# A change to a kernel

A Trainium2 kernel in raw Bass. Each change is traced through the code before it is run; then its result is given, and at the end why.

## The inputs

From the reference program:

~~~python
D_MODEL = 2048
BATCH = 1
SEQ = 256
DEPTH = 1
MOBA_HEADS = 8
MOBA_HEAD_DIM = 128
MOBA_WIDTH = MOBA_HEADS * MOBA_HEAD_DIM
MOBA_BLOCK = 256
MOBA_TOPK = 3
MOBA_Q_CHUNK = 64
PARTIAL_ROPE_DIM = MOBA_HEAD_DIM // 4
MLA_HEADS = 8
MLA_NOPE_DIM = 128
MLA_ROPE_DIM = 64
MLA_V_DIM = 128
MLA_Q_RANK = 512
MLA_KV_RANK = 256
MLA_WIDTH = MLA_HEADS * MLA_V_DIM
MLA_Q_BLOCK = 128
ROPE_THETA = 500000.0
D_FF = -(-8 * D_MODEL // (3 * 256)) * 256
EPS = 1e-6
N_BRANCHES = 2
IN_SIZES = (MOBA_WIDTH, MOBA_WIDTH, MOBA_WIDTH, MLA_Q_RANK, MLA_KV_RANK, MLA_ROPE_DIM, N_BRANCHES * D_MODEL)
IN_COLS = sum(IN_SIZES)
N_MIXERS = 4
HEAD_DIM = 64
N_HEADS = D_MODEL // HEAD_DIM
N_KV_HEADS = N_HEADS // 4
GQA_GROUP = N_HEADS // N_KV_HEADS
WINDOW = 128
Q_BLOCK = 128
DIFF_HEADS = D_MODEL // (2 * HEAD_DIM)
DIFF_V_DIM = 2 * HEAD_DIM
HGRN_HEAD_DIM = 128
HGRN_HEADS = D_MODEL // HGRN_HEAD_DIM
HGRN_CHUNK = 64
IDX_HEADS = 16
IDX_DIM = 64
TOPK_MAX = 256
D_FF_2 = 5632
CONV_WIDTH = 3
def setup_inputs(seed=0):
    out = dict(first_inputs(seed))
    for name, value in second_inputs(seed + 1).items():
        if name != "x":
            out[name + "_2"] = value
    return out
def setup_inputs(seed=0):
    import zlib
    import numpy as np
    out = dict(_drawn_inputs(seed))
    spreads = {}
    factors = {'attn_norm': 4.994, 'q_norm': 8.0, 'kv_norm': 7.242, 'swa_sinks_2': 3.174, 'ffn_norm': 8.0}
    for name, (base, spread) in spreads.items():
        noise = np.random.default_rng([zlib.crc32(name.encode()), seed]).standard_normal(out[name].shape)
        drawn = base * np.exp(spread * noise) if base else spread * noise
        out[name] = __import__('jax').numpy.asarray(drawn.astype(out[name].dtype))
    for name, factor in factors.items():
        out[name] = (out[name] * factor).astype(out[name].dtype)
    return out
~~~

## The kernel

This version passes the check below. Parts that the changes do not touch are left out, as marked.

~~~python
import math
from contextlib import ExitStack
import numpy as np
import concourse.bass as bass
from concourse import mybir
F32 = mybir.dt.float32
F32R = mybir.dt.float32r
BF16 = mybir.dt.bfloat16
I32 = mybir.dt.int32
ALU = mybir.AluOpType
ACT = mybir.ActivationFunctionType
AX = mybir.AxisListType.X
P = 128
D = 2048
S = 256
KT = D // P
FF = 5632
NF = FF // 512
FT = FF // P
EPS = 1e-6
NEG = -1.0e30
RAW = 4
RING = 3
MAGIC = 12582912.0
TWO_PI = 2 * math.pi
SUMS = (0, 1)
PLAIN = (2, 3, 4, 5, 6, 7)
QKV, G1, UQ, UKV, G2, BR, OUT, FFN = 16, 64, 96, 104, 108, 140, 172, 204
DN, IN2, PART, POST, REST, FF2, DN2, END = 380, 468, 516, 524, 540, 548, 724, 812
SQ = (8, 10, 12, 20, 28, 36, 44, 52, 60)
SQ_WIDTH = (D, 512, 256, D, D, D, D, D, D)
def weight_chunks():
    rows = []
    def product(stage, weight, cols, kt, k_from=0, groups=None):
        for g in groups or range(len(cols)):
            c, n = cols[g]
            for k in range(k_from, kt, 2):
                rows.append((stage, g, k, min(2, kt - k), n, weight, c))
# ... lines 39 to 51 left out
    def network(st, f, p):
        rows.append((st, f, 2 * p, 2, 512, "w_" + st, 512 * f))
    def sums(f):
        return [(st, f, p) for p in SUMS for st in ("gate", "up")]
# ... lines 56 to 73 left out
    for k0, k1 in ((0, 8), (8, 12), (12, 14), (14, 16)):
        product("post", "swa_w_out_2", n4, k1, k0, [0, 1])
    product("rest", "swa_w_out_2", n4, KT, 8, [2, 3])
    vals = [(FF + c, n) for c, n in nf]
    for f in range(NF):
# ... lines 79 to 83 left out
def network_chunks(chunks):
    return {(row[0], row[1], row[2] // 2): t for t, row in enumerate(chunks) if row[0] in ("gate", "up")}
def weight_steps(chunks):
    at = network_chunks(chunks)
    rows = [("w", t) for t in range(FFN)]
    for f in range(NF):
        gate = [("w", at["gate", f, p]) for p in PLAIN]
        a, b = (at["gate", f, p] for p in SUMS)
        rows += gate[:2] + [("C", a), ("C", b), gate[2], ("D", a), ("B", a), ("B", b), gate[3], ("E", a), gate[4],
                            ("A", a)] + gate[5:]
        rows += [("w", at["up", f, p]) for p in PLAIN]
    return rows + [("w", t) for t in range(DN, END)]
def ring_slots(work):
    slot, before, used = [], [], {}
    for u, (_, t) in enumerate(work):
        z = min(range(RING + 1 if FFN <= t < DN else RING), key=lambda x: used.get(x, x - 100))
        slot.append(z)
        before.append(used.get(z))
        used[z] = u
    return slot, before
def raw_slots(chunks):
    slot, before, load, used, loads = [], [], [], {}, {}
    for t in range(END):
        if FFN <= t < DN:
# ... lines 108 to 110 left out
            else:
                z = min((4, 5, 6), key=lambda x: used.get(x, x - 100))
        else:
            z = min(range(RAW), key=lambda x: used.get(x, x - 100))
        slot.append(z)
        before.append(used.get(z))
        used[z] = t
        loads[z] = loads.get(z, 0) + 1
        load.append(loads[z])
    return slot, before, load
EMPTIED_BY = {"c": "AA", "qkv": "AA", "g": "AV", "uq": "AV", "ukv": "AV", "a": "VV", "b": "VV", "out": "VV",
              "gate": "VV", "up": "VV", "dn": "VV", "in2": "AA", "part": "AA", "post": "VV", "rest": "VV",
              "dn2": "VV"}
def groups_of(chunks):
    first, last, order = {}, {}, []
    for t, row in enumerate(chunks):
        g = row[:2]
        if g not in first:
            first[g] = t
            order.append(g)
        last[g] = t
    banks, before, rank, users = {}, {}, {}, {}
    counts = {"A": 0, "V": 0}
    wide = 0
    for n, g in enumerate(order):
# ... lines 136 to 139 left out
        banks[g] = (2 * g[1], 2 * g[1] + 1) if g[0] == "dn2" else ((0, 1) if n % 2 == 0 else (2, 3))
        before[g] = users.get(banks[g])
        users[banks[g]] = g
    for g in sorted(before, key=lambda z: last[z]):
        for half in (1, 0) if g[0] == "up" else (0, 1):
            by = "V" if g[0] == "in2" and g[1] in (0, 2) else EMPTIED_BY[g[0]][half]
            counts[by] += 1
            rank[g + (half,)] = (by, counts[by])
    return first, last, order, banks, before, rank
def side_steps(chunks):
    at = [[] for _ in range(END + 1)]
    def put(t, *step):
        at[t].append(step)
# ... lines 153 to 242 left out
    for c, (t0, t1) in enumerate(((484, 487), (500, 503), (508, 512), (516, 521))):
        for b in range(2):
            put(t0 + 1 + b, "qtr", 2 * c + b)
            put(t0 + 2 + b, "qcp", 2 * c + b)
        stages = ("pscore", "psoft", "pexp", "pprob", "pscale", "pptr", "ppcp", "ppv", "py", "pz")
        for e in range(4):
            for j, name in enumerate(stages):
# ... lines 250 to 267 left out
SIDE_BANKS = {"bias": 1, "ctr": 1, "krtr": 1, "qktr": 1, "score": 1, "ptr": 1, "pv": 1, "uqtr": 1, "mktr": 1, "mtr": 1,
              "Ttr": 1, "htr": 1, "ktr": 1, "qtr": 1, "pscore": 2, "pptr": 2, "ppv": 1, "busy": 1, "row": 1}
def side_banks(steps):
    bank, before, last, n = {}, {}, {}, 0
    for t in range(END):
        for name, i in steps[t]:
            if name not in SIDE_BANKS or (name == "row" and i != 1) or (name == "bias" and i != 0):
                continue
            for b in range(SIDE_BANKS[name]):
                use = (name, i, b)
                bank[use] = 4 + n % 4
                before[use] = last.get(bank[use])
                last[bank[use]] = use
                n += 1
    return bank, before, last
def pieces(v, n):
    out = []
    for _ in range(n):
        e = math.floor(math.log2(abs(v)))
        q = 2.0 ** (e - 11)
        p = math.floor(v / q) * q
        out.append(p)
        v -= p
    return out
class Seat:
    def __init__(self, eng):
        self.eng, self.seen = eng, {}
    def wait_ge(self, sem, value):
        assert value > 0
        if value > self.seen.get(sem.name, 0):
            self.seen[sem.name] = value
            self.eng.wait_ge(sem, value)
def build(nc, A):
    ctx = ExitStack()
    with ctx:
        def sb(name, shape, dt=F32):
            return ctx.enter_context(nc.sbuf_tensor(name, shape, dt))
        def region(name, floats):
            sb(name, [P, floats])
            return nc.sbuf_base - 4 * floats
        def at(name, reg, off, shape, dt=F32):
            return nc.alloc_sbuf_tensor_at(name, [P] + shape, dt, offset=reg + 4 * off)
        def sems(names):
            return [ctx.enter_context(nc.semaphore("s_" + n)) for n in names.split()]
# ... lines 312 to 314 left out
        X = sb("X", [P, 2, D])
# ... lines 316 to 321 left out
        TT = at("TT", rT, 0, [KT, 2, S], F32R)
        Th, Tl = TT[:, :, 0, :], TT[:, :, 1, :]
        G = at("G", rH, 0, [4, 2, 2, 512])
        MT = at("MT", rH, 0, [4, 2, 4, S], F32R)
        XT = at("XT", rH, 8192, [KT, S])
        YF = at("YF", rH, 8192, [16, S])
        CTh = at("CTh", rH, 12288, [6, S], F32R)
        CTl = at("CTl", rH, 13824, [6, S], F32R)
        QT = at("QT", rH, 15360, [8, S])
        KTt = at("KTt", rH, 17408, [8, S])
        V = at("V", rH, 19456, [2, 1024])
        QR = at("QR", rH, 21504, [4, S])
        KR = at("KR", rW, 2304, [2, S])
        S1 = at("S1", rW, 0, [4, 384])
        PT1 = at("PT1", rW, 1536, [2, 384])
        HF = at("HF", rH, 0, [FT, S])
        EX = at("EX", rH, 11264, [2, 2, 4, P], F32R)
        TS = at("TS", rH, 13312, [2, 4, 512])
        RX = at("RX", rH, 17408, [3, 1024])
        WX = at("WX", rH, 20480, [2, 1024], F32R)
        FH = at("FH", rH, 11264, [6, 2, 2, S], F32R)
        XS = at("XS", rN, 0, [2, 2, 512])
        ST = at("ST", rN, 0, [4, 512])
        Hh = at("Hh", rH, 0, [FT, S], F32R)
        Hl = at("Hl", rH, 11264, [FT, S], F32R)
        SG = at("SG", rW, 0, [2, 512])
        HID = at("HID", rW, 1024, [2, 2, 512])
        U = at("U", rW, 0, [4, 258])
        SG2 = at("SG2", rW, 1032, [4, S])
        C = at("C", rW, 2056, [3, S])
        KH = at("KH", rH, 0, [8, S], F32R)
        KL = at("KL", rH, 2048, [8, S], F32R)
        MG = at("MG", rH, 0, [2, D])
        VV = at("VV", rH, 4096, [2, 8, 2, 64], F32R)
        QP = at("QP", rH, 6144, [4, 2, S], F32R)
        YH = at("YH", rH, 8192, [16, S], F32R)
        YL = at("YL", rH, 12288, [16, S], F32R)
        BT = at("BT", rH, 16384, [2, 8, S])
        S2a = at("S2a", rH, 20480, [2, 768])
        S2b = at("S2b", rW, 0, [2, 768])
        PH = at("PH", rW, 1536, [2, 768], F32R)
        PL = [at("PL0", rR, 0, [768], F32R), at("PL1", rC, 0, [768], F32R)]
        YS = at("YS", rH, 22016, [2, S])
        PR = at("PR", rT, 6144, [2, 2, 512])
        MG2 = at("MG2", rT, 0, [2, D])
        NAT = at("NAT", rN, 0, [2, 1024])
        GB = at("GB", rN, 0, [D])
# ... lines 369 to 371 left out
        CS = at("CS", rC, 384, [2, 96])
        SN = at("SN", rC, 576, [2, 96])
        GT = sb("GT", [P, 118])
        GFN = sb("GFN", [P, 16])
        CW = sb("CW", [P, 3, 88])
        SK = sb("SK", [P, 32])
        SS = sb("SS", [P, 9, 8])
        MEAN = sb("MEAN", [P, 9, 2])
        RS = sb("RS", [P, 10, 2])
        MHALF = sb("MHALF", [P, 2])
        PF = sb("PF", [P, 2])
        AS = sb("AS", [P, 6, 16])
        JK = sb("JK", [P, 512], BF16)
        RA = at("RA", rR, 0, [2, P])
        RB = at("RB", rR, 256, [2, P])
        RP = at("RP", rR, 512, [2, P])
        PI = sb("PI", [P, 2], I32)
# ... lines 389 to 392 left out
        R = RP[:, :, :].rearrange("p t s -> p (t s)")
        rs_x, rs_q, rs_kv, rs_2, rs_3, rs_4, rs_5, rs_6, rs_7, rs_34 = (RS[:, i, :] for i in range(10))
        bank = [ctx.enter_context(nc.psum_tensor(f"bank{i}", [P, 512], F32)) for i in range(8)]
        lines = nc.dram_tensor("bias_lines", [32, 384], F32)
# ... lines 397 to 407 left out
        s_ropep, s_rope, s_krdup = sems("ropep rope krdup")
        s_thi, s_T, s_Ttr = sems("thi T Ttr")
        s_ctr, s_chi, s_C, s_kz, s_krtr, s_kr = sems("ctr chi C kz krtr kr")
        s_qktr, s_qk, s_uqtr, s_uq, s_mktr, s_mk = sems("qktr qk uqtr uq mktr mk")
# ... lines 412 to 418 left out
        s_psc, s_pbias, s_psink, s_pneg, s_pexp, s_psum, s_prcp, s_ppv = sems(
            "psc pbias psink pneg pexp psum prcp ppv")
        s_pprobV, s_pprobA, s_pptr, s_pptA, s_pptV, s_yt, s_ys, s_yhi2, s_Y2 = sems(
            "pprobV pprobA pptr pptA pptV yt ys yhi2 Y2")
# ... lines 423 to 429 left out
        step_of = {(kind, t): u for u, (kind, t) in enumerate(work)}
        upto = [0] + [step_of["w", t] + 1 if ("w", t) in step_of else None for t in range(END)]
        stands = {u: t for u, (kind, t) in enumerate(work) if kind in "wC"}
        def last_reader(t):
            if ("w", t) in step_of:
                return step_of["w", t]
            return step_of["D", first_sums[chunks[t][1]]]
        def raw_at(t):
            z = rslot[t]
            return raw[:, z, :] if z < RAW else RX[:, z - RAW, :]
        def two(z):
            return z.rearrange("p (b n) -> p b n", b=2)
        def hi_at(u):
            return whi[:, slot[u], :] if slot[u] < RING else WX[:, 0, :]
        def lo_at(u):
            return wlo[:, slot[u], :] if slot[u] < RING else WX[:, 1, :]
        def whole(u):
            kind, t = work[u]
            if kind == "A":
                return TS[:, :, 0, :]
            if kind == "E":
                return TS[:, :, 1, :]
            if kind == "B":
                return TS[:, SUMS.index(chunks[t][2] // 2), 2:4, :]
            if kind == "D":
                return raw[:, 1:4:2, 512:1024]
            return raw_at(t)[:, 0:chunks[t][3] * chunks[t][4]]
        def parted(z, src):
            return two(z) if len(src.shape) == 3 else z[:, 0:src.shape[-1]]
        def ahead(u, c):
            return c < len(work) and c <= u + RING and (slot_before[c] is None or slot_before[c] < u)
        first, last, order, banks, bank_before, emptied = groups_of(chunks)
        steps = side_steps(chunks)
        assert not any(steps[t] for t in range(END) if t not in stands.values())
        num = network_chunks(chunks)
        first_sums = [num["gate", f, SUMS[0]] for f in range(NF)]
        side_bank, side_before, side_last = side_banks(steps)
        group_no = {g: n for n, g in enumerate(z for z in order if z[0] not in ("gate2", "val2"))}
        main_no = {g: n for n, g in enumerate(sorted(bank_before, key=lambda z: last[z]))}
        wide_no = {g: n for n, g in enumerate(z for z in order if z[0] in ("gate2", "val2"))}
        w = {n: A[n].rearrange("l (k p) n -> (l p) k n", p=P) for n in sorted({row[5] for row in chunks})}
        empties = [[] for _ in range(END + 1)]
        for g in order:
            late = {"ukv": 0, "post": 0}.get(g[0], 1)
            if g == ("in2", 0):
                late = 2
            if g == ("c", 0):
                late = 7
            if g == ("rest", 3):
                late = 0
            if g[0] not in ("gate2", "val2"):
                empties[last[g] + late].append(g)
        def halves(z):
            return z.rearrange("p (t n) -> p t n", t=2)
        def emptied_at(g, half):
            by, value = emptied[g + (half,)]
            return (s_emptyA if by == "A" else s_emptyV), value
# ... lines 487 to 525 left out
        def bt_view(c, e, n):
            base = BT[:, c % 2, 2 * e:2 * e + 2, 0:n]
            pat = [list(z) for z in base.ap]
            pat[-1] = [-1, n]
            return bass.AP(base.tensor, base.offset + n - 1, pat)
        def nat_of(i):
            return NAT[:, i % 2, :]
        def ukv_nat(i):
            return halves(NAT[:, i // 2, 512 * (i % 2):512 * (i % 2) + 512])
        def y_parts(h):
            return (CTh[:, h, :], CTl[:, h, :]) if h < 6 else (Th[:, h, :], Tl[:, h, :])
        def sync_program(eng):
            sp = Seat(eng)
            def fetch(t):
                _, _, k0, a, n, name, c = chunks[t]
                if raw_before[t] is not None:
                    sp.wait_ge(s_lo, last_reader(raw_before[t]) + 1)
                out = raw_at(t)[:, 0:a * n].rearrange("p (a n) -> p a n", a=a)
                eng.dma_start(out, w[name][:, k0:k0 + a, c:c + n]).then_inc(l_raw[rslot[t]], 16)
            def fetch_xt(j):
                eng.dma_start(XT[:, 2 * j:2 * j + 2, :], A["x_t"][:, 2 * j:2 * j + 2, :]).then_inc(l_xt[j], 16)
            x_v = A["x"].rearrange("b (t p) d -> p (b t) d", p=P)
            def fetch_x(c):
                eng.dma_start(X[:, :, 512 * c:512 * c + 512], x_v[:, :, 512 * c:512 * c + 512]).then_inc(l_x[c], 16)
# ... lines 550 to 575 left out
            def row_rstd(r):
                if r:
                    po.wait_ge(s_rs, r)
                po.wait_ge(s_mean, r + 1)
                eng.tensor_tensor(RS[:, r, :], MEAN[:, r, :], MHALF[:, :], ALU.pow).then_inc(s_rs, 1)
            def load_bias(c):
                src = bass.AP(lines, 8 * c * 384, [[1, P], [384, 8], [1, S]])
                eng.dma_start(BT[:, c % 2, :, :], src).then_inc((l_bt0, l_bt1)[c % 2], 16)
# ... lines 584 to 633 left out
        def scalar_program(eng):
            ac = Seat(eng)
            def copy(out, src, scale=1.0):
                return eng.activation(out, src, ACT.Copy, scale=scale)
            squares = [0]
            def square(src, r, col):
                if squares[0]:
                    ac.wait_ge(s_sq, squares[0])
                squares[0] += 1
                eng.activation(JK[:, 0:src.shape[-1]], src, ACT.Square,
                               accum_out=SS[:, r, col:col + 1]).then_inc(s_sq, 1)
            def cast(u):
                kind, t = work[u]
                f, second = chunks[t][1], chunks[t][2] // 2 == SUMS[1]
                if kind in "AE":
                    ac.wait_ge(s_add, 6 * f + 4)
                elif kind == "B":
                    ac.wait_ge(s_add, 6 * f + (6 if second else 3))
                elif kind == "D":
                    for p in SUMS:
                        ac.wait_ge(l_raw[rslot[num["up", f, p]]], 16 * raw_load[num["up", f, p]])
                else:
                    ac.wait_ge(l_raw[rslot[t]], 16 * raw_load[t])
                if slot_before[u] is not None:
                    ac.wait_ge(s_mm, slot_before[u] + 1)
                src = whole(u)
                if u == 0:
                    n = chunks[0][4]
                    eng.copy(hi_at(0)[:, 0:n], src[:, 0:n]).then_inc(s_cast0, 1)
                    eng.copy(hi_at(0)[:, n:2 * n], src[:, n:2 * n]).then_inc(s_cast, 1)
                    return
                eng.copy(parted(hi_at(u), src), src).then_inc(s_cast, 1)
            def first_T(j):
                ac.wait_ge(l_xt[j], 16)
                ac.wait_ge(l_gains, 16)
                for k in (2 * j, 2 * j + 1):
                    copy(Th[:, k, :], XT[:, k, :], GT[:, k:k + 1]).then_inc(s_thi, 1)
            def empty(g):
                st, i = g
                b = [bank[z] for z in banks[g]]
                if st not in ("post", "rest", "dn2"):
                    ac.wait_ge(s_mm, upto[last[g] + 1])
                if st == "c":
                    n = (512, 320)[i]
# ... lines 678 to 744 left out
                elif st in ("post", "dn2"):
                    for t in range(2):
                        if t == 0:
                            ac.wait_ge(s_half, main_no[g] + 1)
                        else:
                            ac.wait_ge(s_mm, upto[last[g] + 1])
                        square(b[t][:, :], 6 if st == "post" else 8, 4 * t + i)
                elif st == "rest":
                    for t in range(2):
                        ac.wait_ge(*emptied_at(g, t))
                        square(PR[:, i - 2, t, :], 6, 4 * t + i)
            def side(name, i, t):
                if name == "trig":
                    if i == 4:
# ... lines 759 to 824 left out
                elif name == "Tsp":
# ... lines 826 to 832 left out
                    for z in range(2):
                        k = 2 * (i % 8) + z
                        if 8 <= i < 16:
                            ac.wait_ge(s_gfn, 1)
                        copy(Th[:, k, :], b[:, z * S:(z + 1) * S], gain[:, g0 + k:g0 + k + 1]).then_inc(s_thi, 1)
                    if i in SUMS:
                        e = SUMS.index(i)
# ... lines 840 to 884 left out
                elif name == "qcp":
# ... lines 886 to 890 left out
                    for z in range(2):
                        h = slice(64 * z, 64 * z + 64)
                        copy(QP[h, 2 * b2:2 * b2 + 2, z, :], b[h]).then_inc(s_qhi, 1)
                elif name == "pexp":
                    s, a = pair_scores(i), AS[:, i % 6, :]
                    ac.wait_ge(s_pneg, i + 1)
# ... lines 897 to 900 left out
                    eng.activation(a[:, 4:8], a[:, 4:8], ACT.Exp, bias=0.0, scale=1.0).then_inc(s_pexp, 1)
                elif name == "pscale":
                    s, a = pair_scores(i), AS[:, i % 6, :]
                    ac.wait_ge(s_prcp, i + 1)
# ... lines 905 to 907 left out
                    if i >= 2:
                        ac.wait_ge(s_ppv, i - 1)
                    for z, (lo, hi) in enumerate(((0, 512), (512, 768))):
                        ac.wait_ge(s_pptr, 2 * i + 1 + z)
                        copy(PH[:, i % 2, lo:hi], bank[side_bank["pptr", i, z]][:, 0:hi - lo]).then_inc(s_pptA, 1)
                elif name == "py":
                    ac.wait_ge(s_ppv, i + 1)
                    if i >= 2:
                        ac.wait_ge(s_Y2, i - 1)
                    o = bank[side_bank["ppv", i, 0]]
                    for z in range(2):
                        copy(YS[64 * z:64 * z + 64, i % 2, :], o[64 - 64 * z:128 - 64 * z, S * z:S * z + S]).then_inc(s_yt, 1)
                elif name == "pz":
                    ac.wait_ge(s_ys, 2 * i + 2)
                    copy(YH[:, i, :], YS[:, i % 2, :]).then_inc(s_yhi2, 1)
                elif name == "sq6":
                    for z in range(2):
                        ac.wait_ge(s_upd, UPD_AT[i][z])
                        square(X[:, z, 512 * i:512 * (i + 1)], 7, 4 * z + i)
                elif name == "row":
                    if i == 2:
                        ac.wait_ge(s_rowm, 1)
                        copy(R, bank[side_bank["row", 1, 0]][:, 0:S]).then_inc(s_R, 1)
                elif name == "conv0":
                    st, f = conv_bank(i)
                    ac.wait_ge(s_mm, upto[last[st] + 1])
                    if i >= 3:
                        ac.wait_ge(*conv_done(i - 3))
                    copy(C[:, i % 3, :], bank[banks[st][f]][:, S:512]).then_inc(s_cva, 1)
                elif name == "conv2":
                    if i // 4 % 2 == 0:
                        ac.wait_ge(s_cv4, i + 1)
                        if i // 4 >= 2:
                            ac.wait_ge(s_hid, 4 * (i // 8 - 1) + i % 4 + 1)
                        eng.activation(SG2[:, i % 4, :], C[:, i % 3, :], ACT.Silu, bias=0.0, scale=1.0).then_inc(s_sg2, 1)
                elif name == "conv3":
                    k = 4 * (i // 8) + i % 4
                    ac.wait_ge(s_hid, k + 1)
                    copy(Hh[:, k, :], C[:, i % 3, :]).then_inc(s_h2hi, 1)
            ac.wait_ge(s_mhalf, 1)
            copy(JK[:, 0:2], MHALF[:, :])
            first_T(0)
            cast(0)
            first_T(1)
            cast(1)
            c = 2
            for u in range(len(work)):
                while ahead(u, c):
                    cast(c)
                    c += 1
                if u not in stands:
                    continue
                t = stands[u]
                if t + 2 < 8:
                    first_T(t + 2)
                for g in empties[t]:
                    empty(g)
                for name, i in steps[t]:
                    side(name, i, t)
            for g in empties[END]:
                empty(g)
        def vector_program(eng):
            ve = Seat(eng)
            ropes = [0]
            def rope(nat, off, d, c0, out):
                r = ropes[0]
                ropes[0] += 1
                nh = nat.shape[2]
                if r == 0:
                    ve.wait_ge(s_trig, 8)
                else:
                    ve.wait_ge(s_rope, r)
                ra = RA[:, :, 0:nh * 2 * d].rearrange("p t (h e) -> p t h e", h=nh)
                rb = RB[:, :, 0:nh * 2 * d].rearrange("p t (h e) -> p t h e", h=nh)
                def tab(z, lo, n):
                    return z[:, :, lo:lo + n].unsqueeze(2).to_broadcast([P, 2, nh, n])
                eng.tensor_tensor(ra, nat[:, :, :, off:off + 2 * d], tab(CS, c0, 2 * d), ALU.mult).then_inc(s_ropep, 1)
                eng.tensor_tensor(rb[:, :, :, 0:d], nat[:, :, :, off + d:off + 2 * d], tab(SN, c0, d),
                                  ALU.mult).then_inc(s_ropep, 1)
                eng.tensor_tensor(rb[:, :, :, d:2 * d], nat[:, :, :, off:off + d], tab(SN, c0 + d, d),
                                  ALU.mult).then_inc(s_ropep, 1)
                ve.wait_ge(s_ropep, 3 * r + 3)
                eng.tensor_tensor(out, ra, rb, ALU.add).then_inc(s_rope, 1)
            def subtract(u):
                src = whole(u)
                if u == 0:
                    n = chunks[0][4]
                    ve.wait_ge(s_cast0, 1)
                    eng.tensor_tensor(lo_at(0)[:, 0:n], src[:, 0:n], hi_at(0)[:, 0:n].bitcast(F32),
                                      ALU.subtract).then_inc(s_lo0, 1)
                    ve.wait_ge(s_cast, 1)
                    eng.tensor_tensor(lo_at(0)[:, n:2 * n], src[:, n:2 * n], hi_at(0)[:, n:2 * n].bitcast(F32),
                                      ALU.subtract).then_inc(s_lo, 1)
                    return
                ve.wait_ge(s_cast, u + 1)
                eng.tensor_tensor(parted(lo_at(u), src), src, parted(hi_at(u), src).bitcast(F32),
                                  ALU.subtract).then_inc(s_lo, 1)
            def first_T(j):
                for k in (2 * j, 2 * j + 1):
                    ve.wait_ge(s_thi, k + 1)
                    eng.scalar_tensor_tensor(out=Tl[:, k, :], in0=XT[:, k, :], scalar=GT[:, k:k + 1],
                                             in1=Th[:, k, :].bitcast(F32), op0=ALU.mult,
                                             op1=ALU.subtract).then_inc(s_T, 1)
            def scaled(out, src, rs):
                return eng.tensor_scalar(out, src, rs, None, ALU.mult)
            def empty(g):
                st, i = g
                b = [bank[z] for z in banks[g]]
                if st in ("c", "qkv", "part"):
                    return
                if st not in ("post", "rest", "dn2"):
                    ve.wait_ge(s_mm, upto[last[g] + 1])
                if st == "g":
                    n, ab = divmod(i, 2)
# ... lines 1022 to 1084 left out
                elif st == "post":
                    for t in range(2):
# ... lines 1087 to 1089 left out
                        eng.tensor_tensor(MG[:, t, cs_], b[t][:, :], GB[:, cs_], ALU.mult).then_inc(s_emptyV, 1)
                elif st == "rest":
                    for t in range(2):
                        o = PR[:, i - 2, t, :]
                        if t == 0:
                            ve.wait_ge(s_half, main_no[g] + 1)
                        else:
                            ve.wait_ge(s_mm, upto[last[g] + 1])
                        ve.wait_ge(*emptied_at(("part", i), t))
                        eng.tensor_tensor(o, b[t][:, :], o, ALU.add).then_inc(s_emptyV, 1)
# ... lines 1100 to 1106 left out
            def mean_of(r):
                n = (SQ[r] - (SQ[r - 1] if r else 0)) // 2
                ve.wait_ge(s_sq, SQ[r])
                eng.reduce_sum(MEAN[:, r, :], SS[:, r, 0:2 * n].rearrange("p (t n) -> p t n", n=n),
                               AX).then_inc(s_red, 1)
                ve.wait_ge(s_red, r + 1)
                eng.tensor_scalar(MEAN[:, r, :], MEAN[:, r, :], 1.0 / SQ_WIDTH[r], EPS, ALU.mult,
                                  ALU.add).then_inc(s_mean, 1)
            def update(c):
                for lo, hi in (((0, 256), (256, 512)) if c == 0 else ((512 * c, 512 * (c + 1)),)):
                    for t in range(2):
                        ve.wait_ge(s_rs, 7)
                        if c >= 2:
                            ve.wait_ge(s_mg, 2 * (c - 2) + t + 1)
                        else:
                            ve.wait_ge(*emptied_at(("post", c), t))
                        ve.wait_ge(s_xb, 8)
                        eng.scalar_tensor_tensor(out=X[:, t, lo:hi], in0=MG[:, t, lo:hi], scalar=rs_5[:, t:t + 1],
                                                 in1=X[:, t, lo:hi], op0=ALU.mult, op1=ALU.add).then_inc(s_upd, 1)
            def trig(i):
                if i == 0:
# ... lines 1128 to 1131 left out
                    for t in range(2):
                        eng.tensor_scalar(ang[:, 48 * t:48 * t + 48], freq[:, :], PF[:, t:t + 1], None,
                                          ALU.mult).then_inc(s_ang, 1)
                elif i in (1, 2):
# ... lines 1136 to 1138 left out
                    ve.wait_ge(s_nn, 2 * i - 1)
                    eng.tensor_scalar(nn, nn, -MAGIC, None, ALU.add).then_inc(s_nn, 1)
                    ve.wait_ge(s_nn, 2 * i)
                    for j, p in enumerate(pieces(TWO_PI, 4)):
# ... lines 1143 to 1145 left out
                elif i == 3:
                    PIF = 3.1415925
                    ve.wait_ge(s_ang, 10)
                    eng.tensor_scalar(ang, ang, PIF, -PIF, ALU.min, ALU.max).then_inc(s_ang, 1)
                    ve.wait_ge(s_ang, 11)
                    eng.tensor_scalar(nn, ang, -1.0, None, ALU.mult).then_inc(s_nn, 1)
                    ve.wait_ge(s_nn, 5)
                    eng.tensor_tensor(nn, nn, ang, ALU.max).then_inc(s_nn, 1)
                    ve.wait_ge(s_nn, 6)
                    eng.tensor_scalar(nn, nn, -1.0, math.pi / 2, ALU.mult, ALU.add).then_inc(s_nn, 1)
                elif i in (5, 6):
# ... lines 1157 to 1159 left out
                    for h, sign in ((0, -1.0), (1, 1.0)):
                        oo = slice(o + h * d, o + h * d + d)
                        eng.tensor_scalar(CS[:, :, oo], c3[:, :, f0:f0 + d], 1.0, None, ALU.mult).then_inc(s_trig, 1)
                        eng.tensor_scalar(SN[:, :, oo], s3[:, :, f0:f0 + d], sign, None, ALU.mult).then_inc(s_trig, 1)
            def side(name, i, t):
                if name == "trig":
# ... lines 1166 to 1187 left out
                elif name == "krope":
# ... lines 1189 to 1192 left out
                    ve.wait_ge(s_rope, 1)
                    eng.tensor_scalar(rp[:, :, 1, :], rp[:, :, 0, :], 1.0, None, ALU.mult).then_inc(s_krdup, 1)
                elif name == "qkrope":
                    nv = halves(nat_of(i)).rearrange("p t (h e) -> p t h e", h=4)
                    ve.wait_ge(*emptied_at(("qkv", i), 1))
                    rope(nv, 0, 16, 0, nv[:, :, :, 0:32])
                elif name == "soft":
# ... lines 1200 to 1203 left out
                        ve.wait_ge(l_lines, 16)
                    if i >= 4:
                        ve.wait_ge(s_ptr, i - 3)
                    scale = P ** -0.5 if i < 8 else (P + 64) ** -0.5
                    eng.scalar_tensor_tensor(out=s, in0=bank[side_bank["score", i, 0]][:, 0:384], scalar=scale,
                                             in1=mask[:, :], op0=ALU.mult, op1=ALU.add).then_inc(s_msk, 1)
                    ve.wait_ge(s_msk, i + 1)
                    if i >= 6:
                        ve.wait_ge(s_prob, 2 * (i - 6) + 2)
                    eng.reduce_max(a[:, 0:1], s[:, 0:P], AX).then_inc(s_max, 1)
                    eng.reduce_max(a[:, 1:2], s[:, P:384], AX).then_inc(s_max, 1)
                    ve.wait_ge(s_max, 2 * i + 2)
                    eng.tensor_scalar(a[:, 2:4], a[:, 0:2], -1.0, None, ALU.mult).then_inc(s_neg, 1)
                elif name == "prob":
                    s, a = S1[:, i % 4, :], AS[:, i % 6, :]
                    ve.wait_ge(s_exp, 2 * i + 2)
                    eng.reciprocal(a[:, 6:8], a[:, 4:6]).then_inc(s_rcp, 1)
                    ve.wait_ge(s_rcp, i + 1)
                    for z, (lo, hi) in enumerate(((0, P), (P, 384))):
                        scaled(s[:, lo:hi], s[:, lo:hi], a[:, 6 + z:7 + z]).then_inc(s_prob, 1)
                elif name == "uqrope":
                    n4 = halves(nat_of(i))[:, :, 0:384].rearrange("p t (h e) -> p t h e", h=2)
                    for z in range(2):
                        ve.wait_ge(*emptied_at(("uq", i), z))
                    if i:
                        ve.wait_ge(s_uqtr, 2 * i)
                    else:
                        ve.wait_ge(s_krtr, 1)
                    rope(n4, P, 32, 32, RP[:, :, :].rearrange("p t (h e) -> p t h e", h=2))
                elif name == "ysplit":
                    for h in (2 * i, 2 * i + 1):
                        ve.wait_ge(s_yhi, h + 1)
                        hi, lo = y_parts(h)
                        eng.tensor_tensor(lo, YF[:, h, :], hi.bitcast(F32), ALU.subtract).then_inc(s_Y, 1)
                elif name == "msp":
                    b = bank[side_bank["mtr", i, 0]]
                    for z in range(2):
                        ve.wait_ge(s_mhi, 2 * i + 2)
                        kk = 2 * (i % 2) + z
                        eng.tensor_tensor(MT[:, i // 2, 1, kk, :], b[:, z * S:(z + 1) * S],
                                          MT[:, i // 2, 0, kk, :].bitcast(F32), ALU.subtract).then_inc(s_M, 1)
                elif name == "Tsp":
                    b = bank[side_bank["Ttr", i, 0]]
                    gain = GFN if 8 <= i < 16 else GT
                    g0 = (16, 0, 80)[i // 8]
                    for z in range(2):
                        k = 2 * (i % 8) + z
                        ve.wait_ge(s_thi, 16 + 2 * i + 2)
                        if i in SUMS:
                            ve.wait_ge(s_xs, 2 * SUMS.index(i) + 2)
                        eng.scalar_tensor_tensor(out=Tl[:, k, :], in0=b[:, z * S:(z + 1) * S],
                                                 scalar=gain[:, g0 + k:g0 + k + 1], in1=Th[:, k, :].bitcast(F32),
                                                 op0=ALU.mult, op1=ALU.subtract).then_inc(s_T, 1)
                elif name == "ex0":
                    a11, a21, a12, a22 = (XS[:, i, 0, z * P:(z + 1) * P] for z in range(4))
                    s1, s2, s3, s4 = (XS[:, i, 1, z * P:(z + 1) * P] for z in range(4))
                    ve.wait_ge(s_xs, 2 * i + 2)
                    eng.tensor_tensor(s1, a21, a22, ALU.add).then_inc(s_xsum, 1)
                    eng.tensor_tensor(s3, a11, a21, ALU.subtract).then_inc(s_xsum, 1)
                    ve.wait_ge(s_xsum, 4 * i + 1)
                    eng.tensor_tensor(s2, s1, a11, ALU.subtract).then_inc(s_xsum, 1)
                    ve.wait_ge(s_xsum, 4 * i + 3)
                    eng.tensor_tensor(s4, a12, s2, ALU.subtract).then_inc(s_xsum, 1)
                elif name == "ex2":
                    ve.wait_ge(s_exhi, i + 1)
                    hi, lo = (EX[:, i, z, :, :].rearrange("p a s -> p (a s)") for z in range(2))
                    eng.tensor_tensor(lo, XS[:, i, 1, :], hi.bitcast(F32), ALU.subtract).then_inc(s_ex, 1)
                elif name in ("add0", "add1"):
                    f, c = divmod(i, 2)
                    z = raw[:, 2 * c:2 * c + 2, :].rearrange("p c (k n) -> p (c k) n", k=2)
                    if name == "add0":
                        for st in ("gate", "up"):
                            n = num[st, f, SUMS[c]]
                            ve.wait_ge(l_raw[rslot[n]], 16 * raw_load[n])
                        if f:
                            ve.wait_ge(s_lo, step_of["A", first_sums[f - 1]] + 1)
                        eng.tensor_tensor(TS[:, c, 0:2, :], z[:, 2:4, :], z[:, 0:3:2, :], ALU.subtract).then_inc(s_add, 1)
                    else:
                        ve.wait_ge(s_add, 3 * i + 1)
                        eng.tensor_tensor(TS[:, c, 2, :], z[:, 3, :], TS[:, c, 0, :], ALU.subtract).then_inc(s_add, 1)
                        ve.wait_ge(s_add, 3 * i + 2)
                        eng.tensor_tensor(TS[:, c, 3, :], z[:, 1, :], TS[:, c, 2, :], ALU.subtract).then_inc(s_add, 1)
                elif name == "sum":
                    f, j = divmod(i, 2)
                    p6, p7, p5 = (ST[:, z, :] for z in (1, 2, 3))
                    ve.wait_ge(s_snap, 4 * f + 3 + j)
                    if j == 0:
                        eng.tensor_tensor(p6, p6, ST[:, 0, :], ALU.add).then_inc(s_sum, 1)
                        ve.wait_ge(s_sum, 4 * f + 1)
                        eng.tensor_tensor(p7, p7, p6, ALU.add).then_inc(s_sum, 1)
                    else:
                        ve.wait_ge(s_sum, 4 * f + 2)
                        eng.tensor_tensor(p6, p6, p5, ALU.add).then_inc(s_sum, 1)
                        eng.tensor_tensor(p5, p5, p7, ALU.add).then_inc(s_sum, 1)
                elif name == "form":
# ... lines 1299 to 1324 left out
                elif name == "psoft":
# ... lines 1326 to 1349 left out
                    eng.tensor_tensor(dv, sk, av, ALU.subtract).then_inc(s_psink, 1)
                    eng.tensor_scalar(a[:, 12:16], a[:, 0:4], -1.0, None, ALU.mult).then_inc(s_pneg, 1)
                elif name == "pprob":
                    s, a = pair_scores(i), AS[:, i % 6, :]
                    ve.wait_ge(s_pexp, 5 * i + 5)
# ... lines 1355 to 1375 left out
                elif name == "gain":
                    cs_ = slice(512 * i, 512 * (i + 1))
                    for z in range(2):
                        ve.wait_ge(*emptied_at(("rest", i), z))
                        ve.wait_ge(l_g1, 16)
                        eng.tensor_tensor(MG[:, z, cs_], PR[:, i - 2, z, :], GB[:, cs_], ALU.mult).then_inc(s_mg, 1)
                elif name == "update":
                    update(i)
                elif name == "row":
                    if i == 0:
                        eng.memset(RB[:, 0, :], 1.0).then_inc(s_rowd, 1)
                        ve.wait_ge(s_rs, 8)
                        for z in range(2):
                            eng.tensor_scalar(RA[:, z, :], ident[:, :], rs_6[:, z:z + 1], None,
                                              ALU.mult).then_inc(s_rowd, 1)
                        eng.memset(U[:, :, 0:2], 0.0).then_inc(s_uz, 1)
                elif name == "conv0":
                    st, f = conv_bank(i)
                    b, u, cc = bank[banks[st][f]], U[:, i % 4, :], C[:, i % 3, :]
                    ve.wait_ge(s_cva, i + 1)
                    eng.tensor_tensor(cc, b[:, 0:S], cc, ALU.add).then_inc(s_cv0, 1)
                    ve.wait_ge(s_cv0, i + 1)
                    ve.wait_ge(s_R, 1)
                    ve.wait_ge(s_uz, 1)
                    if i >= 4:
                        ve.wait_ge(s_cv4, i - 3)
                    eng.tensor_tensor(u[:, 2:258], cc, R, ALU.mult).then_inc(s_cv1, 1)
                    ve.wait_ge(s_cv1, i + 1)
                    ft = conv_tile(i)
                    ve.wait_ge(l_cw, 16)
                    scaled(cc, u[:, 0:S], CW[:, 0, ft:ft + 1]).then_inc(s_cv2, 1)
                elif name == "conv1":
                    u, cc, ft = U[:, i % 4, :], C[:, i % 3, :], conv_tile(i)
                    ve.wait_ge(s_cv2, i + 1)
                    eng.scalar_tensor_tensor(out=cc, in0=u[:, 1:257], scalar=CW[:, 1, ft:ft + 1], in1=cc, op0=ALU.mult,
                                             op1=ALU.add).then_inc(s_cv3, 1)
                    ve.wait_ge(s_cv3, i + 1)
                    eng.scalar_tensor_tensor(out=cc, in0=u[:, 2:258], scalar=CW[:, 2, ft:ft + 1], in1=cc, op0=ALU.mult,
                                             op1=ALU.add).then_inc(s_cv4, 1)
                elif name == "conv2":
                    if i // 4 % 2 == 1:
                        k = 4 * (i // 8) + i % 4
                        cc = C[:, i % 3, :]
                        ve.wait_ge(s_cv4, i + 1)
                        ve.wait_ge(s_sg2, k + 1)
                        eng.tensor_tensor(cc, cc, SG2[:, i % 4, :], ALU.mult).then_inc(s_hid, 1)
                elif name == "conv4":
                    k = 4 * (i // 8) + i % 4
                    ve.wait_ge(s_h2hi, k + 1)
                    eng.tensor_tensor(Hl[:, k, :], C[:, i % 3, :], Hh[:, k, :].bitcast(F32),
                                      ALU.subtract).then_inc(s_H2, 1)
            first_T(0)
            subtract(0)
            first_T(1)
            subtract(1)
            c = 2
            for u in range(len(work)):
                t = stands.get(u)
                first_empties = t == last["rest", 3]
                if first_empties:
                    for g in empties[t]:
                        empty(g)
                while ahead(u, c):
                    subtract(c)
                    c += 1
                if t is None:
                    continue
                if t + 2 < 8:
                    first_T(t + 2)
                if not first_empties:
                    for g in empties[t]:
                        empty(g)
                for name, i in steps[t]:
                    side(name, i, t)
            b = [bank[z] for z in banks["dn2", 3]]
            for t in range(2):
                m = MEAN[:, 8, t:t + 1]
                ve.wait_ge(s_sq, SQ[8] - 1 + t)
                eng.reduce_sum(m, SS[:, 8, 4 * t:4 * t + 4], AX).then_inc(s_red, 1)
                ve.wait_ge(s_red, 9 + t)
                eng.tensor_scalar(m, m, 1.0 / SQ_WIDTH[8], EPS, ALU.mult, ALU.add).then_inc(s_mean, 1)
                eng.tensor_tensor(MG2[:, t, 1536:D], b[t][:, :], GB[:, 1536:D], ALU.mult).then_inc(s_emptyV, 1)
                ve.wait_ge(s_rs, 9 + t)
                for c in range(4):
                    xs = slice(512 * c, 512 * (c + 1))
                    ve.wait_ge(*emptied_at(("dn2", c), t))
                    eng.scalar_tensor_tensor(out=X[:, t, xs], in0=MG2[:, t, xs], scalar=rs_7[:, t:t + 1],
                                             in1=X[:, t, xs], op0=ALU.mult, op1=ALU.add).then_inc(s_fin, 1)
        def tensor_program(eng):
            pe = Seat(eng)
            def operand(st, k):
                if st in ("c", "qkv", "g"):
                    pe.wait_ge(s_T, k + 1)
                    return Th[:, k, :], Tl[:, k, :]
                if st == "uq":
                    pe.wait_ge(s_C, k + 1)
                    return CTh[:, k, :], CTl[:, k, :]
                if st == "ukv":
                    pe.wait_ge(s_C, 4 + k + 1)
                    return CTh[:, 4 + k, :], CTl[:, 4 + k, :]
                if st in ("a", "b"):
                    h = k + (8 if st == "b" else 0)
                    pe.wait_ge(s_Y, h + 1)
                    return y_parts(h)
                if st == "out":
                    pe.wait_ge(s_M, k + 1)
                    return MT[:, k // 4, 0, k % 4, :], MT[:, k // 4, 1, k % 4, :]
                if st in ("gate", "up"):
                    pe.wait_ge(s_T, 16 + k + 1)
                    return Th[:, k, :], Tl[:, k, :]
                if st == "in2":
                    pe.wait_ge(s_T, 32 + k + 1)
                    return Th[:, k, :], Tl[:, k, :]
                if st in ("part", "post", "rest"):
                    pe.wait_ge(s_Y2, k + 1)
                    return YH[:, k, :], YL[:, k, :]
                assert st == "dn2"
                pe.wait_ge(s_H2, k + 1)
                return Hh[:, k, :], Hl[:, k, :]
            begun = set()
            def begins(g, half):
                if (g, half) in begun:
                    return False
                begun.add((g, half))
                if g[0] == "dn2":
                    pe.wait_ge(s_cv0, 84 if g[1] < 2 else 88)
                elif bank_before[g]:
                    pe.wait_ge(*emptied_at(bank_before[g], half))
                return True
            def hidden(i, k):
                j = 22 * (i // 2) + k // 2
                pe.wait_ge(s_F, j + 1)
                return FH[:, j % 6, 0, k % 2, :], FH[:, j % 6, 1, k % 2, :]
            def stream_sums(u):
# ... lines 1510 to 1517 left out
                def rows(k, half):
                    ts = slice(half * P, (half + 1) * P)
                    return Th[:, k, ts], Tl[:, k, ts]
                def sums_of_rows(p, z):
                    e = SUMS.index(p)
                    return EX[:, e, 0, z - 1, :], EX[:, e, 1, z - 1, :]
# ... lines 1524 to 1538 left out
                for b, (g, half, (lh, ll)) in enumerate(products):
                    fresh = begins(g, half)
                    if (g, half) == (up, 1):
                        fresh = (kind in "CB" and one == SUMS[0]) or (kind in "EA" and b == 0)
                    o = bank[banks[g][half]]
                    eng.matmul(o[:, :], lh, hi[:, b, :], start=fresh, stop=False)
                    eng.matmul(o[:, :], lh, lo[:, b, :], start=False, stop=False)
                    read = (kind in "CB" and one == SUMS[1] and b == 0) or (kind in "EA" and b == 1)
                    mm = eng.matmul(o[:, :], ll, hi[:, b, :], start=False, stop=read)
                mm.then_inc(s_mm, 1)
            def stream(u):
# ... lines 1550 to 1558 left out
                if st == "up":
                    pe.wait_ge(s_snap, 4 * i + 4)
                ends = last[g] == t
                for ts_ in ((0,), (1,)) if ends else ((0, 1),):
                    for kk in range(a):
# ... lines 1564 to 1567 left out
                        for half in ts_:
                            start = begins(g, half) or (st == "up" and half == 1 and kk == 0
                                                        and t == num["up", i, PLAIN[0]])
                            o, ts = bank[banks[g][half]][:, 0:n], slice(half * P, (half + 1) * P)
# ... lines 1572 to 1594 left out
            def stream_t(u):
# ... lines 1596 to 1601 left out
                if first[g] == t:
                    no = wide_no[g]
                    if no == 0:
                        for z in (2, 3):
                            for half in range(2):
                                pe.wait_ge(*emptied_at(("rest", z), half))
                    elif no == 1:
                        for z in range(4, 8):
# ... lines 1610 to 1621 left out
            def take(name, i, b=0):
                use = (name, i, b)
                if side_before[use]:
                    pe.wait_ge(*side_freed(side_before[use]))
                return bank[side_bank[use]]
            def turn(out, src):
                return eng.transpose(out, src, ident[:, :])
            def side(name, i):
                if name == "bias":
                    if i == 0:
# ... lines 1632 to 1812 left out
            for u, (kind, t) in enumerate(work):
# ... lines 1814 to 1820 left out
                else:
                    stream(u)
                if u in stands:
                    for name, i in steps[stands[u]]:
                        side(name, i)
        def form_used(j):
            h, p = divmod(j, 22)
            return DN + 44 * h + (2 if h and p == 0 else 2 * p + 1 if p < 18 else p + 22)
        PAIR_PARTS = ((0, 128), (128, 256), (256, 512), (512, 768))
        UPD_AT = ((3, 4), (5, 6), (7, 8), (9, 10))
        def pair_scores(i):
            return (S2a if i % 4 < 2 else S2b)[:, i % 2, :]
        def conv_bank(i):
            g, f = divmod(i, 4)
            return (("gate2", "val2")[g % 2], g // 2), f
        def conv_tile(i):
            g, f = divmod(i, 4)
            return (g % 2) * FT + 4 * (g // 2) + f
        def conv_done(i):
            k = 4 * (i // 8) + i % 4 + 1
            return (s_H2, k) if i // 4 % 2 else (s_sg2, k)
        block = ctx.enter_context(nc.Block())
        @block.sync
        def _(eng):
            sync_program(eng)
        @block.gpsimd
        def _(eng):
            gpsimd_program(eng)
        @block.scalar
        def _(eng):
            scalar_program(eng)
        @block.vector
        def _(eng):
            vector_program(eng)
        @block.tensor
        def _(eng):
            tensor_program(eng)
def constants():
    f = np.float32
    c = np.zeros((P, 560), f)
    c[:, 0:128] = np.eye(P, dtype=f)
    tri = np.where(np.arange(P)[None, :] <= np.arange(P)[:, None], 0.0, NEG).astype(f)
    c[:, 128:256] = tri
    c[:, 384:512] = tri
    for o, d in ((512, 32), (528, 64)):
        fr = f(500000.0) ** (-np.arange(0, d, 2, dtype=f) / f(d))
        c[:, o:o + d // 2] = fr.astype(f)[None, :]
    b = np.zeros((32, 768), f)
    b[:, 384:768] = NEG
# ... lines 1870 to 1878 left out
_INS = ["x", "positions", "w_in", "w_uq", "w_ukv", "w_branch_a", "w_branch_b", "w_out", "w_gate", "w_up", "w_down",
        "final_norm", "rel_bias_table_2", "norm_g_2", "ffn_w_up_2", "ffn_w_down_2", "swa_w_in_2", "swa_w_out_2",
        "swa_sinks_2"]
def column_rows(a):
    return a.reshape(-1, P).T
def kernel(**inputs):
# ... lines 1885 to 1897 left out
    for name, a in arrays.items():
        feed[f"in_{name}_dram"] = a
        args[name] = nc.dram_tensor(f"in_{name}_dram", a.shape, _mybir.dt.from_np(a.dtype), kind="ExternalInput").ap()
    args["out"] = nc.dram_tensor("out_0_dram", (1, S, D), F32, kind="ExternalOutput").ap()
# ... lines 1902 to 1905 left out
~~~

## The check

Each version is built for the chip and then run in the instruction-level simulator with its race detector on. The run must end, and the outputs must be finite and agree with the reference within bounds. A version can fail by a data race, a semaphore race, a deadlock, NaN or inf, wrong values, a read of memory that it has not written, or a refusal by the build. The simulator fills memory that was never written with NaN and refuses most reads of bytes that still belong to an earlier tile. The race detector takes semaphore waits and drains, with what follows from them, as order. Queue order serves between TensorE's matmuls and transposes, except in the row-tile case below; on another engine it does not order a compute instruction's write after an earlier compute instruction's read, whatever the distance. It also counts as data races, when nothing orders them, two engines on one PSUM bank and 32-partition quadrant, reads included; two matmuls from different row tiles of one tiling mode into one bank and quadrant; and two Pool instructions in which different Q7 cores both read or both write the same 16 partitions, the cores being counted from each operand's start partition. A wait on an engine's compute instruction covers its earlier compute instructions. Most reads of SBUF or PSUM bytes last written under another tensor's name are refused, padding included.

## Change 1, to the kernel above

~~~diff
--- before.py
+++ after.py
@@ -952,18 +952,22 @@
             cast(1)
             c = 2
             for u in range(len(work)):
+                t = stands.get(u)
+                for name, i in steps[t] if t is not None else ():
+                    if name in ("pexp", "pscale"):
+                        side(name, i, t)
                 while ahead(u, c):
                     cast(c)
                     c += 1
-                if u not in stands:
+                if t is None:
                     continue
-                t = stands[u]
                 if t + 2 < 8:
                     first_T(t + 2)
                 for g in empties[t]:
                     empty(g)
                 for name, i in steps[t]:
-                    side(name, i, t)
+                    if name not in ("pexp", "pscale"):
+                        side(name, i, t)
             for g in empties[END]:
                 empty(g)
         def vector_program(eng):
@@ -1248,7 +1252,7 @@
                     g0 = (16, 0, 80)[i // 8]
                     for z in range(2):
                         k = 2 * (i % 8) + z
-                        ve.wait_ge(s_thi, 16 + 2 * i + 2)
+                        ve.wait_ge(s_thi, 16 + 2 * i + 1 + z)
                         if i in SUMS:
                             ve.wait_ge(s_xs, 2 * SUMS.index(i) + 2)
                         eng.scalar_tensor_tensor(out=Tl[:, k, :], in0=b[:, z * S:(z + 1) * S],
@@ -1431,22 +1435,26 @@
             c = 2
             for u in range(len(work)):
                 t = stands.get(u)
-                first_empties = t == last["rest", 3]
-                if first_empties:
+                if t == last["rest", 3]:
                     for g in empties[t]:
                         empty(g)
+                    for name, i in steps[t]:
+                        side(name, i, t)
+                for name, i in steps[t] if t is not None else ():
+                    if name == "pprob":
+                        side(name, i, t)
                 while ahead(u, c):
                     subtract(c)
                     c += 1
-                if t is None:
+                if t is None or t == last["rest", 3]:
                     continue
                 if t + 2 < 8:
                     first_T(t + 2)
-                if not first_empties:
-                    for g in empties[t]:
-                        empty(g)
+                for g in empties[t]:
+                    empty(g)
                 for name, i in steps[t]:
-                    side(name, i, t)
+                    if name != "pprob":
+                        side(name, i, t)
             b = [bank[z] for z in banks["dn2", 3]]
             for t in range(2):
                 m = MEAN[:, 8, t:t + 1]
~~~

### Trace

1. Hunks in order.
   - Scalar main loop: `pexp` and `pscale` of step t run before the `cast(c)` loop, `first_T` and `empty(g)`. The others stay after. It touches S2a/S2b, AS, PH? (only if scheduled there), s_pexp, and whatever `pscale` signals.
   - Vector `Tsp`: the wait on s_thi goes from `16 + 2 * i + 2` to `16 + 2 * i + 1 + z`. It touches the PSUM bank `side_bank["Ttr", i, 0]`, Th, Tl, s_T.
   - Vector main loop: at t == last["rest", 3] the empties and all sides come before the subtracts. `pprob` moves before the subtracts at every step.

2. Scalar hunk, control flow. `stands.get(u)` is None for kinds A, B, D, E, since stands is built from `kind in "wC"`. Then the generator is over `()` and nothing runs. The conditional expression binds as the iterable, so `steps[None]` is never evaluated. Each side runs once: first loop with the two names, last loop with the rest.

3. Scalar hunk, waits. `pexp` opens with `ac.wait_ge(s_pneg, i + 1)`. s_pneg is incremented in Vector `psoft`, the stage before `pexp` in the list `"pscore", "psoft", "pexp", "pprob", "pscale"`. Can this form a cycle with a cast? Were psoft in the same step t, Vector would reach it after subtract(c) for c up to u+2, which waits `s_cast, c + 1`, and the scalar would now hold those casts behind pexp: a cycle. So the step offset matters. The puts of the e loop are left out (lines 250 to 267). If psoft stands at an earlier step than pexp, Vector reaches psoft(t-1) after subtracts up to u-1+2, whose casts the scalar issued at u-1 or before, and no cycle closes. The printed lines do not settle the offset, and no guess is made.

4. `pscale` opens with `ac.wait_ge(s_prcp, i + 1)`, met by Vector `pprob`. Vector `pprob` now stands before the subtracts too and needs `s_pexp, 5 * i + 5`. With both at one t, the scalar executes pexp and pscale in list order and Vector executes pprob ahead of its subtracts, so pprob needs no cast of that step. This pair closes by `if name == "pprob": side(name, i, t)` standing above `while ahead(u, c)`.

5. Semaphore counts under the move. s_pexp, s_prcp and s_pneg carry ordinals per i. Is the order between i kept? All pexp move alike and all pscale move alike, so i stays ascending inside each name. Relative to `pptA` copies or `py` the scalar order changes only inside a step, and those take their own waits, such as `ac.wait_ge(s_pptr, 2 * i + 1 + z)`. Squares keep their order because none moves.

6. Vector `Tsp`, who increments s_thi. `first_T` on the scalar gives 2 per j for j = 0..7, total 16. Scalar `Tsp` gives, for z = 0 then 1,
   `copy(Th[:, k, :], b[:, z * S:(z + 1) * S], gain[...]).then_inc(s_thi, 1)`.
   For i = 2: z=0 brings s_thi to 21, z=1 to 22. Before the change Vector waited for 22 in both trips. Now it waits for 21 at z=0 and 22 at z=1. For i = 12: 41 and 42. For i = 23: 63 and 64. The data dependence on Th[:, k, :] is right: trip z reads Th of k = 2*(i%8)+z, written by exactly the increment waited for. The read-after-write of Th closes.

7. What else do the two engines share in that window? Both read `b = bank[side_bank["Ttr", i, 0]]`. SIDE_BANKS gives "Ttr" one bank, so both halves sit in one 2 KiB bank: columns 0:256 are z=0 and 256:512 are z=1, of `[P, 512]` F32. The scalar's z=1 copy reads `b[:, 256:512]` on partitions 0-127. Vector's z=0 `scalar_tensor_tensor` has `in0=b[:, 0:256]`, also partitions 0-127. Same bank, all four quadrants, two engines, both reads. The Trainium skill's PSUM page states that a ScalarE read together with a VectorE read of one bank and quadrant raises the collision even at disjoint columns, and the check counts reads as well.

8. Is there another order between those two? Take i = 2, which is not in SUMS = (0, 1), so the extra `s_xs` wait is absent.
   - Vector's z=0 needs s_thi ≥ 21, met when the scalar's z=0 copy completes. The z=1 copy is the next scalar engine instruction in the printed loop and gives 22.
   - `Seat` drops a wait only if an equal or larger value was seen. Vector's other printed waits on s_thi are in `first_T` (at most 16), and Tsp i=1 asked for at most 20. No larger value was seen.
   - Does another wait cover it? Vector's subtract waits for s_cast concern casts ahead of u. The scalar issues those before its sides of t, hence before the Tsp copies. A wait on them covers only earlier scalar instructions.
   - The reverse direction: the scalar's z=1 copy waits for nothing from Vector's z=0; the only printed wait in its loop is `s_gfn` for 8 <= i < 16.
   So the accesses are unordered. The old wait `16 + 2 * i + 2` was what kept the scalar clear of the bank.

9. For i = 0 and 1 the s_xs wait `2 * SUMS.index(i) + 2` is still taken by Vector. The scalar's XS lines follow its two Th copies under `if i in SUMS:` and are left out in part (lines 840 on). They may cover the z=1 copy there. That leaves i = 2..7 and all later i, up to 23 by the `(16, 0, 80)[i // 8]` table, uncovered. The sibling code `msp` still uses `ve.wait_ge(s_mhi, 2 * i + 2)` for both z, which keeps its bank clear.

10. Vector main loop at last["rest", 3]. REST is 540 and the next stage starts at 548, so this t is 547 at the latest. After the special block runs all sides, the loop for `pprob` runs again for the same t. Would a pprob be issued twice? The last query unit starts at (516, 521), and the rest group multiplies YH up to k = 15 after `s_Y2, k + 1`, so every pair has gone through pprob, ppv, py before that group's last matmul. A pprob placed at 547 could not precede them, so no duplicate arises. The `continue` on that t skips the second empties and sides.

11. Sides before subtracts at that t: they follow `empty(("rest", 3))` (late = 0). Which sides stand there is in side_steps, left out. The scalar runs its casts before its own empties, and those casts need only raw loads and `s_mm, slot_before[u] + 1` with `slot_before[c] < u`, so Vector standing still inside a side does not by itself block the casts for this u.

12. Weighing. Order of meeting: Tsp with i ≥ 2 feeds `gate`/`up` through `s_T, 16 + k + 1`, the FFN at 204 onward, whereas pexp, pprob and the special t lie at 484 and later. Any doubt left from step 3 would therefore be met after the bank conflict. The conflict of step 8 exists on every schedule, because order is missing and not merely late. The forecast is a data race on the Ttr bank, between the scalar's second-half read and Vector's first-half read.

Verdict before the run: it fails with a data race (chance of passing: 4 in 100).

### Result

The version failed with a data race.

~~~text
PsumBankConflict: PSUM bank conflict (core 0): DVE READ(bank7) and the earlier Activation READ(bank7) both use PSUM bank 7, partitions 0-31, and nothing orders them: the earlier instruction is Activation instruction #409 and engine DVE is only synchronized with Activation instructions through #408.
Prior Instruction I-2719 : ACT Activation out=[dt.float32r@TT_49_set+2560:[[8192, 128], [1, 256]]] in=[dt.float32@bank7_set+256:[[512, 128], [1, 256]], 0, dt.float32@GT_set+21:[[118, 128], [1, 1]], 0] func=ActivationFunctionType.Copy  update:S[s_thi]++1
Current Instruction I-6754 : DVE TensorScalarPtr wait:S[s_thi]>=21 out=[dt.float32r@TT_49_set+2304:[[8192, 128], [1, 256]]] in=[dt.float32@bank7_set:[[512, 128], [1, 256]], dt.float32@GT_set+20:[[118, 128], [1, 1]], dt.float32@TT_49_set+2048:[[8192, 128], [1, 256]]] op0=AluOpType.mult reverse0=False op1=AluOpType.subtract reverse1=False apply_transpose=False is_tensor_scalar_addr=False is_scalar_tensor_tensor=True is_tensor_tensor_scan=False negate_second_output=False  update:S[s_T]++1
~~~

## Trying a fix

Step 8 of the trace found this fault. Vector is DVE I-6754 with `S[s_thi]>=21` (i = 2, z = 0), reading bank7 from column 0. Activation instruction #409, I-2719, reads the same bank from column 256 as z = 1, and the wait reaches only #408.

~~~diff
--- before.py
+++ after.py
@@ -1253,5 +1253,5 @@
                     for z in range(2):
                         k = 2 * (i % 8) + z
-                        ve.wait_ge(s_thi, 16 + 2 * i + 1 + z)
+                        ve.wait_ge(s_thi, 16 + 2 * i + 2)
                         if i in SUMS:
                             ve.wait_ge(s_xs, 2 * SUMS.index(i) + 2)
~~~

Waiting for `16 + 2 * i + 2` in both trips puts both scalar reads of the Ttr bank before either Vector read, 22 for i = 2 and 64 for i = 23. No count changes, and the scalar copies wait for nothing new. The moved pexp, pscale and pprob and the sides at `last["rest", 3]` stay. They come later in the run, so a fault in them could have been hidden; it would likely be a deadlock from a left-out step offset. Chance of passing: 80 in 100.

The patched version passed the check.

The run confirms that the wider wait closes the bank conflict and shows no second fault; the patched version was not run on a chip. It is a cure. It gives up the overlap of the scalar's z = 1 copy with Vector's z = 0 trip, and keeps both loop reorderings, which the passing run tested together and no run tested one without the other. The printed Vector `msp` keeps its wait at `2 * i + 2` for both trips; the change did not touch it.

## Why change 1 failed

The deciding rule is printed in the check: two engines on one bank and 32-partition quadrant count as a data race, reads included. The Trainium skill's PSUM page agrees, and says that colliding readers mostly get wrong data. Before the change, the count of both copies protected the bank. A chip would be exposed whenever the two reads overlap, which is likely here since the second copy directly follows; not run on a chip.

The trace in hindsight. Steps 7 and 8 decided it and hold. The numbers in step 6 recount correctly, and i = 2, the example of step 8, is the pair reported. Step 12 is too wide where it says that Tsp with i ≥ 2 feeds `gate`/`up`: by `operand`, only i up to 7 does, and i = 8 to 15 feed `in2` through `s_T, 32 + k + 1`. The order of meeting it draws from i = 2 stands.

Steps 3 and 11 left cycles open because `side_steps` is cut. The patched version keeps both loop reorderings and passes, so they cause no deadlock in the simulator, and nothing in the run speaks against step 10, which expects no duplicate `pprob`. Step 4 takes s_prcp to be raised by `pprob`, whose lines are partly left out. Step 9 guessed that `s_xs` may cover i = 0 and 1; a first report at i = 2 makes that likely.

To carry over. When a wait is narrowed to the exact increment that produced the operand, check whether any producer instruction that the narrower wait no longer covers uses the same PSUM bank and quadrant with no other order, even as a read of other columns; the wider count may have been guarding the bank rather than the data.
